# A change to a kernel

A Trainium2 kernel in raw Bass. Each change is traced through the code before it is run; then its result is given, and at the end why.

## The inputs

From the reference program:

~~~python
D_MODEL = 1024
BATCH = 1
SEQ = 512
DEPTH = 2
N_MIX_HEADS = 16
HEAD_DIM = D_MODEL // N_MIX_HEADS
N_HEADS_DIL = 6
DILATED_PAIRS = ((128, 1), (512, 4), (2048, 16))
N_HEADS_DIFF = 4
DIFF_QK_DIM = HEAD_DIM // 2
N_HEADS_SB = 6
D_MIX = (N_HEADS_DIL + N_HEADS_DIFF + N_HEADS_SB) * HEAD_DIM
IN_SIZES = (N_HEADS_DIL * HEAD_DIM,) * 3 + (N_HEADS_DIFF * 2 * DIFF_QK_DIM,) * 2 + (N_HEADS_DIFF * HEAD_DIM,) + (N_HEADS_SB * HEAD_DIM,) * 3
D_IN = sum(IN_SIZES)
D_FF = 2816
Q_BLOCK = 128
NORM_EPS = 1e-6
N_NORMS = 6
D_MIX_2 = D_MODEL
HG_WIDTH = D_MIX_2 // 2
HG_HEAD_DIM = 128
HG_HEADS = HG_WIDTH // HG_HEAD_DIM
HG_CHUNK = 64
NSA_WIDTH = D_MIX_2 - HG_WIDTH
NSA_HEAD_DIM = 64
NSA_HEADS = NSA_WIDTH // NSA_HEAD_DIM
NSA_KV_GROUPS = 2
NSA_HPG = NSA_HEADS // NSA_KV_GROUPS
CMP_BLOCK = 32
CMP_STRIDE = 16
CMP_HIDDEN = 128
SLC_BLOCK = 64
SLC_TOPK = 16
SLC_LOCAL = 2
WINDOW = 512
Q_BLOCK_2 = 64
N_BUCKETS = 32
MAX_DISTANCE = 128
ALPHA = (2.0 * DEPTH) ** 0.25
def setup_inputs(seed=0):
    out = dict(first_inputs(seed))
    for name, value in second_inputs(seed + 1).items():
        if name != "x":
            out[name + "_2"] = value
    return out
def setup_inputs(seed=0):
    import zlib
    import numpy as np
    out = dict(_drawn_inputs(seed))
    spreads = {}
    factors = {'diff_subln_gain': 3.321,
     'hg_lb_param_2': 4.544,
     'hg_norm_w_2': 8.0,
     'cmp_pos_k_2': 64.0,
     'cmp_pos_v_2': 47.011,
     'rel_bias_2': 8.0}
    for name, (base, spread) in spreads.items():
        noise = np.random.default_rng([zlib.crc32(name.encode()), seed]).standard_normal(out[name].shape)
        drawn = base * np.exp(spread * noise) if base else spread * noise
        out[name] = __import__('jax').numpy.asarray(drawn.astype(out[name].dtype))
    for name, factor in factors.items():
        out[name] = (out[name] * factor).astype(out[name].dtype)
    return out
~~~

## The kernel

This version passes the check below. Parts that the changes do not touch are left out, as marked.

~~~python
from contextlib import ExitStack
import math
import numpy as np
import concourse.bass as bass
from concourse import mybir
F32 = mybir.dt.float32
F32R = mybir.dt.float32r
BF16 = mybir.dt.bfloat16
ALU = mybir.AluOpType
ACT = mybir.ActivationFunctionType
AX_X = mybir.AxisListType.X
P = 128
S = 512
NT = S // P
D = 1024
KD = D // P
FF = 2816
KF = FF // P
DEPTH = 2
NSLOT = 2
WIDE = KD * P
# ... lines 22 to 29 left out
DH = 64
QA, KA, QB, KB, QC, KC = 0, 3, 6, 8, 10, 13
HG = 4
NSA = 8
LEVELS = 7
CMP_END = 31
NCMP = 31
VG = 280
VG_ROWS = (2, 2, 2, 2)
class Layout:
    def __init__(self, tensor, width):
        self.tensor, self.width, self.at = tensor, width, 0
# ... lines 42 to 48 left out
def build(nc, t):
    ctx = ExitStack()
    with ctx:
        def sb(name, shape, dt=F32):
            return ctx.enter_context(nc.sbuf_tensor(name, shape, dt))
        bank = [ctx.enter_context(nc.psum_tensor(f"bank{i}", [P, 512], F32)) for i in range(8)]
        base = -(-nc.sbuf_base // 64) * 64
        def at(name, floats, shape, dt=F32):
            n = int(np.prod(shape[1:])) * (2 if dt == BF16 else 4)
            assert base + 4 * floats + n <= nc.sbuf_usable_end, name
            return nc.alloc_sbuf_tensor_at(name, shape, dt, offset=base + 4 * floats)
        xT = at("xT", 0, [P, KD, S])
        yT = at("yT", 4096, [P, KD, S])
        hH = at("hH", 8192, [P, KD, S], F32R)
        hL = at("hL", 12288, [P, KD, S], F32R)
        ring = at("ring", 16384, [P, NSLOT, WIDE])
        wH = at("wH", 18432, [P, NSLOT, WIDE], F32R)
        wL = at("wL", 20480, [P, NSLOT, WIDE], F32R)
        work = at("work", 22528, [P, 3072])
        small = at("small", 25600, [P, 512])
        mats = at("mats", 26112, [P, 7, P])
        matsb = at("matsb", 27008, [P, 2, P], BF16)
# ... lines 71 to 76 stand in the diff
        mix = at("mix", M, [P, MW])
        projT = mix[:, 0:16 * S].rearrange("p (c s) -> p c s", c=16)
        nsem = {}
        def sem(name):
            nsem[name] = ctx.enter_context(nc.semaphore(name))
            return nsem[name]
        slot_in = [sem(f"slot_in{i}") for i in range(NSLOT)]
        w_hi = sem("w_hi")
        w_lo = sem("w_lo")
        slots_done = sem("slots_done")
# ... lines 87 to 91 left out
        h_hi = sem("h_hi")
# ... lines 93 to 95 left out
        g_free = sem("g_free")
# ... lines 97 to 103 left out
        h_ready = sem("h_ready")
        par_in = sem("par_in")
# ... lines 106 to 111 stand in the diff
        s_ready = sem("s_ready")
        p_max = sem("p_max")
# ... lines 114 to 134 left out
        w_in1 = sem("w_in1")
# ... lines 136 to 138 left out
        c_out = sem("c_out")
        c_done = sem("c_done")
# ... lines 141 to 169 left out
        gnext = small[:, 344:352]
# ... lines 171 to 173 left out
        onesD, blk64, negL, ident, negones = (mats[:, i, :] for i in (ONES, BLK, NEGL, IDENT, OFF))
        def slot_sem(eng, n, i=0, per=0):
# ... lines 176 to 183 stand in the diff
        def load(eng, n, src, width, i=0, per=0):
            if per or n >= NSLOT:
                eng.wait_ge(w_lo, i * per + (n - NSLOT + 1))
            eng.dma_start(ring[:, n % NSLOT, 0:width], src).then_inc(slot_in[n % NSLOT], 16)
        def stream(eng, layer, arr, first, count, n0, width):
            def src(k):
                return arr[bass.ds(layer, 1), bass.ds(k, 1), :, 0:width].rearrange("a b p n -> (a b p) n")
            head = max(0, NSLOT - n0)
            for k in range(head):
                load(eng, n0 + k, src(first + k), width)
            loops = (count - head) // NSLOT
            if loops:
                with eng.Fori(0, loops) as i:
                    for k in range(head, head + NSLOT):
                        load(eng, n0 + k, src(i * NSLOT + (first + k)), width, i, NSLOT)
            for k in range(head + loops * NSLOT, count):
                load(eng, n0 + k, src(first + k), width)
        def stream_down(eng, layer, arr, first, n0):
            with eng.Fori(0, KD // 2) as i:
                for k in range(6):
                    w = DOWN[k % 3] * P
                    load(eng, n0 + k, arr[bass.ds(layer, 1), bass.ds(i * 6 + (first + k), 1), :, 0:w]
                         .rearrange("a b p n -> (a b p) n"), w, i, 6)
        def hi(eng, n, width=WIDE, i=0, per=0):
# ... lines 208 to 223 stand in the diff
        def los(eng, a, b):
            for n in range(a, b):
                lo(eng, n, width(n))
        def add_squares(eng, r, m, i=0, per=0):
# ... lines 228 to 232 left out
            eng.tensor_tensor(acc, acc, sq[:, m % 2, :], ALU.add).then_inc(sq_used, 1)
        def sum_x_squares(eng, p):
            eng.wait_ge(xsq_ready, 8 * p + 8)
            eng.tensor_reduce(acc, yT[:, :, :].rearrange("p c s -> p s c"), AX_X, ALU.add).then_inc(xsq_summed, 1)
# ... lines 237 to 239 left out
        def pe_stat_in(eng, p, columns=False):
# ... lines 241 to 246 left out
        def act_root(eng, q, eps, on=6):
# ... lines 248 to 251 left out
            eng.activation(lnv, bank[on][:, :], ACT.Ln, bias=eps).then_inc(ln_ready, 1)
            eng.wait_ge(ln_ready, q + 1)
# ... lines 254 to 260 stand in the diff
                else:
                    eng.activation(hH[:, m, :], xT[:, m, :], ACT.Copy, scale=gains[:, m:m + 1]).then_inc(h_hi, 1)
                if squares:
                    eng.activation(yT[:, m, :], xT[:, m, :], ACT.Square).then_inc(xsq_ready, 1)
        def rest(eng, h0, m, gains):
            eng.wait_ge(h_hi, h0 + m + 1)
            if gains is None:
                eng.tensor_tensor(hL[:, m, :], xT[:, m, :], hH[:, m, :], ALU.subtract).then_inc(h_ready, 1)
            else:
                eng.scalar_tensor_tensor(hL[:, m, :], xT[:, m, :], gains[:, m:m + 1], hH[:, m, :],
                                         ALU.mult, ALU.subtract).then_inc(h_ready, 1)
# ... lines 272 to 276 left out
        def dve_post(eng, q, n, g, h0=None, gains=None):
            eng.wait_ge(rs_ready, q + 1)
            for m in range(KD + 2):
                if m < KD:
                    normed(eng, n, m, g)
                if m >= 2 and h0 is not None:
                    rest(eng, h0, m - 2, gains)
        def pool_post(eng, n):
# ... lines 285 to 309 stand in the diff
                pe_stat_in(eng, stat)
            slot(0, 1, 1)
            with eng.Fori(1, KF // 2) as i:
# ... lines 313 to 319 stand in the diff
                kc = 0
                for s, tiles_ in enumerate(DOWN):
                    n = n1 + 3 * m + s
                    landed(eng, n, i, 3 * per)
                    for b in range(tiles_):
                        if first and kc in (0, KF - 2, KF - 1):
                            eng.wait_ge(g_free, KF * (c + 1) + 2 - (2, 1, 0)[(0, KF - 2, KF - 1).index(kc)])
                        mm = product(eng, bank[4 + m % 2][:, :], n, b * P, (b + 1) * P,
                                     guH[:, kc, :], guL[:, kc, :], kc == 0, kc == KF - 1)
                        kc += 1
                    mm.then_inc(slots_done, 1)
# ... lines 331 to 345 left out
        def act_y(eng, r, n1, per_tile, m, i=0, per=0):
# ... lines 347 to 349 left out
        def dve_y(eng, r, m, i=0, per=0):
# ... lines 351 to 359 left out
        def act_silu(eng, c, n0, stat=None):
            def silu(k, i=0):
                if stat is None:
                    eng.wait_ge(g_free, i * 2 + (KF * c + k + 1))
                    eng.wait_ge(slots_done, i * 4 + (n0 + 2 * k + 1))
                    src = bank[k][:, :]
                else:
# ... lines 367 to 389 stand in the diff
            def pair(i, per):
                for m in range(2):
                    for s in range(3):
                        hi(eng, n1 + 3 * m + s + 2, WIDE, i, 3 * per)
# ... lines 394 to 413 left out
        def dve_ffn(eng, c, n0, scaled):
            steps = 3 if scaled else 2
            with eng.Fori(0, KF // 2) as i:
                for k in range(2):
# ... lines 418 to 423 left out
                    eng.wait_ge(slots_done, i * 4 + (n0 + 2 * k + 2))
# ... lines 425 to 429 left out
                    eng.wait_ge(silu_ready, i * 2 + (KF * c + k + 1))
# ... lines 431 to 433 left out
                    eng.wait_ge(gsteps, i * (2 * steps) + (g + 2))
                    eng.tensor_tensor(at_l, full, at_h, ALU.subtract).then_inc(g_free, 1)
# ... lines 436 to 454 stand in the diff
                    pe_stat_in(eng, stat, columns=True)
        def dve_proj_T(eng, n0, scales):
            for j, f in enumerate(scales):
                eng.wait_ge(slots_done, n0 + j + 1)
                eng.scalar_tensor_tensor(projT[:, j, :], bank[j % 3][:, :], f, rs,
                                         ALU.mult, ALU.mult).then_inc(tp_free, 1)
        def act_proj_T(eng, n0, a, z, place, scale, forget):
            for j in range(a, z):
# ... lines 463 to 470 stand in the diff
            for n in range(n0, n0 + slots):
                hi(eng, n, width(n))
        def pe_proj_N(eng, n0, banks, w=512, per=(2, 2, 2, 2), taken=None):
            kc = 0
            for s, count in enumerate(per):
# ... lines 476 to 482 stand in the diff
                            eng.wait_ge(vp_free, taken[tile])
                        x, y = (v[:, kc, tile * P:(tile + 1) * P] for v in (hH, hL))
                        eng.matmul(out, x, a, start=(kc == 0), stop=False)
                        eng.matmul(out, x, b, start=False, stop=False)
                        mm = eng.matmul(out, y, a, start=False, stop=(kc == KD - 1))
                    kc += 1
                mm.then_inc(slots_done, 1)
        def dve_proj_N(eng, n0, banks, dst, w=512, slots=4, scale=None):
            eng.wait_ge(slots_done, n0 + slots)
            for b in range(NT):
                if scale is None:
                    eng.tensor_copy(dst[:, b, :], bank[banks[b]][:, 0:w]).then_inc(vp_free, 1)
                else:
                    eng.tensor_scalar(dst[:, b, :], bank[banks[b]][:, 0:w], scale[:, b:b + 1], None,
                                      ALU.mult).then_inc(vp_free, 1)
# ... lines 498 to 502 left out
        PR = 8
        prob = [sc.take(S) for _ in range(PR // 2)]
        probT = sc.take(4 * S * 2).rearrange("p (b j s) -> p b j s", b=2, j=NT)
        stat = sc.take(64)
# ... lines 507 to 524 left out
        def operands(h, w):
            if h < DIL:
                lo = (h % 2) * DH
                return QA + h // 2, KA + h // 2, lo, lo + DH
            g = h - DIL
            lo = (g % 2) * DH + w * 32
            return QB + g // 2, KB + g // 2, lo, lo + 32
        def pe_soft(eng):
            eng.wait_ge(tp_free, 16)
            def scores(k):
                u, w = maps[k]
                h, i = units[u]
                q, kk, lo, hi = operands(h, w)
# ... lines 538 to 541 left out
            def turn(u):
# ... lines 543 to 549 left out
                for j in range(i + 1):
                    for k in ks:
                        mm = eng.matmul(bank[3 + u % 2][:, j * P:(j + 1) * P], prob[k % PR][:, j * P:(j + 1) * P],
# ... lines 553 to 672 left out
        def pe_stick(eng):
# ... lines 674 to 696 left out
            def pv(h):
# ... lines 698 to 701 left out
                for a in range(NT):
                    mm = eng.matmul(bank[7][lo:lo + DH, a * P:S], V1[:, a, 640 + h * DH:640 + (h + 1) * DH],
# ... lines 704 to 715 left out
        def dve_stick(eng):
# ... lines 717 to 720 left out
            for h in range(SB):
                eng.wait_ge(z_ready, h + 1)
                eng.wait_ge(z_ln, h + 1)
                for a in range(NT):
                    c0, c1 = zcols(a, a * P, S)
# ... lines 726 to 731 left out
        def act_stick(eng):
            def first(h):
# ... lines 734 to 736 left out
                for a in range(NT):
                    c0, c1 = zcols(a, a * P, S)
# ... lines 739 to 746 left out
            def weights(h):
# ... lines 748 to 750 left out
                for a in range(NT):
                    c0, c1 = zcols(a, a * P, S)
# ... lines 753 to 765 left out
        def pe_out(eng, n0, free):
            def col(m):
                free(eng, m)
                landed(eng, n0 + m)
                for kc in range(KD):
                    mm = product(eng, bank[4 + m % 2][:, :], n0 + m, kc * P, (kc + 1) * P,
                                 hH[:, kc, :], hL[:, kc, :], kc == 0, kc == KD - 1)
# ... lines 773 to 779 stand in the diff
            def clear(eng, quarter):
                for name in names[quarter::4]:
                    eng.sem_clear(nsem[name])
                for name in names[quarter::4]:
                    if name in found:
                        eng.sem_inc(nsem[name], found[name])
# ... lines 786 to 792 left out
            def _(dve):
                clear(dve, 2)
            @block.gpsimd
# ... lines 796 to 855 stand in the diff
        A, B = 2 * KF, 3 * KD
# ... lines 857 to 863 stand in the diff
            with nc.Block() as block:
                @block.sync
                def _(sp):
                    sp.dma_start(small[:, 0:48], of_layer(layer, "gains1")).then_inc(par_in, 16)
# ... lines 868 to 874 stand in the diff
                    sp.dma_start(tab1, t["table1"]).then_inc(tab_in, 16)
# ... lines 876 to 887 stand in the diff
                    pe_soft(pe)
                    pe_stick(pe)
                    pe.wait_ge(o_taken, 8)
                    pe.wait_ge(d_out, 4)
                    pe_out(pe, n_out, rms_free(1))
# ... lines 893 to 898 stand in the diff
                    act.wait_ge(par_in, 64)
                    act_split(act, 0, gcol[:, 16:24], True)
                    act_hi(act, n_in + 2, 2)
                    act_root(act, 2, EPS_RMS)
                    act.activation(rlog, bank[7][:, 0:NT], ACT.Ln, bias=EPS_RMS).then_inc(r_steps, 1)
                    act.wait_ge(r_steps, 1)
                    act.activation(rcol, rlog, ACT.Exp, scale=-0.5).then_inc(r_steps, 1)
# ... lines 906 to 910 left out
                    for m in range(KD):
                        act_y(act, 1, n_out, 1, m)
                        hi(act, n_out + m + 2)
                    act_root(act, 3, EPS_RMS)
# ... lines 915 to 920 stand in the diff
                    dve.wait_ge(par_in, 64)
                    dve.tensor_scalar(ghalf, gcol, 0.5, None, ALU.mult).then_inc(seq, 1)
# ... lines 923 to 925 left out
                    dve.tensor_reduce(lamtmp[:, 0:2], lamprod, AX_X, ALU.add).then_inc(seq, 1)
# ... lines 927 to 932 stand in the diff
                    sum_x_squares(dve, 1)
                    dve.wait_ge(rs_ready, 3)
                    dve_proj_T(dve, n_in, [-DH ** -0.5] * 3 + [1.0] * 3 + [-32 ** -0.5] * 2 + [1.0] * 2
# ... lines 936 to 940 left out
                    dve.tensor_tensor(lamtmp[:, 4:5], lamtmp[:, 3:4], lamtmp[:, 2:3], ALU.subtract).then_inc(seq, 1)
                    dve.wait_ge(seq, 5)
                    dve.tensor_scalar(negcol, lamtmp[:, 4:5], lam_in[:, 128:129], None, ALU.subtract).then_inc(seq, 1)
# ... lines 944 to 956 left out
                def _(pool):
                    pool_ffn(pool, n_ffn0)
                    pool_post(pool, 0)
                    los(pool, n_in + 2, n_out + 2)
                    pool_diff(pool)
                    los(pool, n_out + 2, n_ffn1 + 2)
# ... lines 963 to 968 stand in the diff
        yflat = yT[:, :, :].rearrange("p c s -> p (c s)")
        sc = Layout(mix, MW)
        sc.take(16 * S)
        forget_at = sc.at
        LF = sc.take(2048).rearrange("p (b n) -> p b n", b=NT)
        HV = sc.take(2048).rearrange("p (b n) -> p b n", b=NT)
# ... lines 975 to 982 left out
        vg = sc.take(NT * VG).rearrange("p (b n) -> p b n", b=NT)
# ... lines 984 to 993 left out
        sc.at = both_at
# ... lines 995 to 1001 left out
        ST = sc.take(512).rearrange("p (r s) -> p r s", r=4)
# ... lines 1003 to 1007 left out
        QI = yflat[:, 3584:4096].rearrange("p (r s) -> p r s", r=4)
# ... lines 1009 to 1152 left out
            def update(u):
                h, b = divmod(u, NT)
                if b == NT - 1:
                    return
                n = 3 * h + b
                if n:
                    eng.wait_ge(st_ready, n)
                eng.matmul(bank[7][:, 0:P], KDE[:, b, h * P:(h + 1) * P], HV[:, b, h * P:(h + 1) * P],
                           start=True, stop=True).then_inc(u_ready, 1)
# ... lines 1162 to 1289 left out
        sc.at = both_at
# ... lines 1291 to 1401 left out
        def act_nsa(eng):
# ... lines 1403 to 1415 left out
            for u in range(NU + 2):
                if u < NU:
                    i = u % NT
                    for w in range(3):
# ... lines 1420 to 1422 left out
                        eng.activation(p3[u % 3][:, w, 0:m], p3[u % 3][:, w, 0:m], ACT.Exp, scale=-1.0,
                                       bias=st3[:, a:a + 1], accum_out=st3[:, 16 + a:17 + a]).then_inc(p_exp, 1)
# ... lines 1425 to 1430 left out
        def dve_sum(eng, q, n1, per_tile, m, i=0, per=0):
# ... lines 1432 to 1437 left out
        def add_output(eng, q, m, i=0, per=0):
# ... lines 1439 to 1452 left out
        def dve_ln(eng, q, g, h0=None):
            eng.wait_ge(stat_ready, q + 1)
            for m in range(KD):
                eng.tensor_tensor(yT[:, m, :], yT[:, m, :], bank[6][:, :], ALU.subtract).then_inc(c_ready, 1)
            dve_post(eng, q, 8 * q, g, h0)
        def pool_ln(eng, q, b):
            for m in range(KD):
                eng.wait_ge(t_ready, 8 * q + m + 1)
                eng.tensor_scalar(xT[:, m, :], tmp[:, m % 2, :], b[:, m:m + 1], None, ALU.add).then_inc(x_ready, 1)
# ... lines 1462 to 1465 left out
                eng.activation(sq[:, m % 2, :], yT[:, m, :], ACT.Square).then_inc(sq_ready, 1)
            act_root(eng, q, EPS_LN, 7)
# ... lines 1468 to 1474 stand in the diff
                @block.sync
                def _(sp):
                    sp.dma_start(par, of_layer(layer, "par2")).then_inc(par_in, 16)
                    sp.dma_start(small[:, 0:32], of_layer(layer, "ln2")).then_inc(par_in, 16)
                    sp.dma_start(flags, of_layer(layer, "flags")).then_inc(par_in, 16)
# ... lines 1480 to 1486 stand in the diff
                    stream(sp, layer, t["w8_2"], 5, 19, n_in2 + 5, WIDE)
                    for k, c in enumerate(VG_ROWS):
# ... lines 1489 to 1509 stand in the diff
                    pe_hgrn_keys(pe)
                    pe_hgrn(pe)
                    pe_nsa(pe)
                    pe.wait_ge(o_taken, 4)
                    pe.wait_ge(hmix, 12)
                    pe_out(pe, n_out2, ln_free(0))
# ... lines 1516 to 1521 stand in the diff
                    def place(j):
                        return KCM + j if j < 4 else j - 4
                    def scale(p):
                        return -DH ** -0.5 if NQ <= p < NQ + 4 else 1.0
# ... lines 1526 to 1530 left out
                    for h in range(HG):
                        act.activation(projT[:, HGT + h, :], projT[:, HGT + h, :], ACT.Silu).then_inc(silu_g, 1)
# ... lines 1533 to 1535 left out
                    act.activation(gate, vg[:, :, 256:280], ACT.Exp, scale=-1.0).then_inc(gate_ready, 1)
# ... lines 1537 to 1539 left out
                    for m in range(KD):
                        hi(act, n_out2 + m + 2)
                    act_ln(act, 0)
                    act_split(act, 0, None, False)
                    act_silu(act, 0, n_ffn2)
# ... lines 1545 to 1559 stand in the diff
                    dve_nsa(dve)
                    for m in range(KD):
                        dve_sum(dve, 0, n_out2, 1, m)
# ... lines 1563 to 1571 left out
                    dve_sum(dve, 1, n_ffn2 + A, 3, KD - 1)
                    add_output(dve, 1, KD - 1)
# ... lines 1574 to 1585 stand in the diff
            @block.sync
            def _(sp):
                sp.dma_start(t["out"], xT[:, :, :]).then_inc(io, 16)
                sp.wait_ge(io, 16)
def alibi(n):
    return 2.0 ** (-8.0 * np.arange(1, n + 1, dtype=np.float32) / np.float32(n))
def constants():
# ... lines 1593 to 1601 left out
    mats = np.zeros((7, P, P), np.float32)
    mats[0] = -1.0
    mats[1] = 1.0 / D
    mats[2] = (j // DH == k // DH) / DH
    mats[3] = -1.0 * (j >= k)
    mats[4] = np.eye(P)
    mats[5] = j > k
    mats[6] = np.where(j >= k, -BIG, 0.0)
# ... lines 1610 to 1629 left out
def laid_out(x, norm_gains, w_ffn_gate, w_ffn_up, w_ffn_down, w_in, w_out, diff_lambda, diff_subln_gain, **second):
# ... lines 1631 to 1649 left out
    tail = np.array(init, np.float32).reshape(DEPTH, 1, 1)
    a["lam"] = np.broadcast_to(np.concatenate([lam, tail], 2), (DEPTH, P, 129))
    gain = np.concatenate([diff_subln_gain] * 2, 1)[:, :, None]
# ... lines 1653 to 1661 stand in the diff
    nf = np.maximum(n, 1).astype(np.float32)
    large = exact + (np.log(nf / np.float32(exact)) / np.float32(math.log(128 / exact)) * np.float32(16)).astype(np.int32)
    return np.where(n < exact, np.maximum(n, 0), np.minimum(large, 31))
def constants_2():
    x = np.arange(640)
    dist = S - 1 - x
    onehot = np.zeros((33, 640), np.float32)
    seen = dist >= 0
    onehot[bucket(dist)[seen], x[seen]] = -1.0
# ... lines 1671 to 1682 left out
def laid_out_2(a, w_in_2, hg_lb_param_2, hg_norm_w_2, cmp_pos_k_2, cmp_w1_k_2, cmp_w2_k_2, cmp_pos_v_2,
# ... lines 1684 to 1690 left out
    w8, w11, vg, w1, par = [], [], [], {"k": [], "v": []}, []
    ln = []
    order = [h * DH + g * 4 * DH + d for h in range(4) for g in range(2) for d in range(DH)]
    for l in range(DEPTH):
        c = np.cumsum([0, 512, 512, 512, 512, 512] + [128] * 6 + [24])
        hq, hf, hi, hg, nq, kc, vc, ks, vs, kw, vw, gt = (w_in_2[l][:, c[i]:c[i + 1]] for i in range(12))
        turned = np.concatenate([hq, hg, nq[:, order]], 1)
# ... lines 1698 to 1706 left out
        ln.append(np.concatenate([by_partition(v[l]) for v in (ln1_g_2, ln1_b_2, ln2_g_2, ln2_b_2)], 1))
# ... lines 1708 to 1714 left out
def kernel(**inputs):
# ... lines 1716 to 1722 left out
    t["bias"] = nc.dram_tensor("bias", (P, NSA, S), F32).ap()
# ... lines 1724 to 1728 left out
~~~

## The check

Each version is built for the chip and then run in the instruction-level simulator with its race detector on. The run must end, and the outputs must be finite and agree with the reference within bounds. A version can fail by a data race, a semaphore race, a deadlock, NaN or inf, wrong values, a read of memory that it has not written, or a refusal by the build. The simulator fills memory that was never written with NaN and refuses most reads of bytes that still belong to an earlier tile.

## Change 1, to the kernel above

~~~diff
--- before.py
+++ after.py
@@ -71,6 +71,8 @@
         M = 27136
         guH = at("guH", M, [P, KF, S], F32R)
         guL = at("guL", M + KF * S, [P, KF, S], F32R)
+        spareH = at("spareH", M + (2 * KF - 4) * S, [P, WIDE], F32R)
+        spareL = at("spareL", M + (2 * KF - 2) * S, [P, WIDE], F32R)
         gfull = at("gfull", M + 2 * KF * S, [P, 2, S])
         MW = ((nc.sbuf_usable_end - base) // 4 - M - S) // 16 * 16
         acc = at("acc", M + MW, [P, S])[:, :]
@@ -106,6 +108,8 @@
         par_ready = sem("par_ready")
         seq = sem("seq")
         io = sem("io")
+        x_in = [sem(f"x_in{i}") for i in range(4)]
+        bias_out = ctx.enter_context(nc.semaphore("bias_out"))
         r_steps = sem("r_steps")
         tp_free = sem("tp_free")
         vp_free = sem("vp_free")
@@ -176,8 +180,13 @@
             eng.wait_ge(slot_in[n % NSLOT], i * (16 * per // NSLOT) + 16 * (n // NSLOT + 1))
         def landed(eng, n, i=0, per=0):
             eng.wait_ge(w_lo, i * per + (n + 1))
-        def product(eng, out, n, c0, c1, hi, lo, first, last):
-            a, b = wH[:, n % NSLOT, c0:c1], wL[:, n % NSLOT, c0:c1]
+        spares = set()
+        def parts_of(n, per=0):
+            if per == 0 and n in spares:
+                return spareH[:, :], spareL[:, :]
+            return wH[:, n % NSLOT, :], wL[:, n % NSLOT, :]
+        def product(eng, out, n, c0, c1, hi, lo, first, last, per=0):
+            a, b = (v[:, c0:c1] for v in parts_of(n, per))
             eng.matmul(out, a, hi, start=first, stop=False)
             eng.matmul(out, a, lo, start=False, stop=False)
             return eng.matmul(out, b, hi, start=False, stop=last)
@@ -208,16 +217,17 @@
             if n >= total_slots[0]:
                 return
             slot_sem(eng, n, i, per)
-            if per or n >= NSLOT:
+            if per or (n >= NSLOT and n not in spares):
                 eng.wait_ge(slots_done, i * per + (n - NSLOT + 1))
-            eng.activation(wH[:, n % NSLOT, 0:width], ring[:, n % NSLOT, 0:width], ACT.Copy).then_inc(w_hi, 1)
+            eng.activation(parts_of(n, per)[0][:, 0:width], ring[:, n % NSLOT, 0:width], ACT.Copy).then_inc(w_hi, 1)
         def lo(eng, n, width=WIDE, i=0, per=0):
             if n >= total_slots[0]:
                 return
             eng.wait_ge(w_hi, i * per + (n + 1))
-            eng.tensor_tensor(wL[:, n % NSLOT, 0:width], ring[:, n % NSLOT, 0:width],
-                              wH[:, n % NSLOT, 0:width], ALU.subtract).then_inc(w_lo, 1)
-        total_slots = [2]
+            h, l = parts_of(n, per)
+            eng.tensor_tensor(l[:, 0:width], ring[:, n % NSLOT, 0:width], h[:, 0:width],
+                              ALU.subtract).then_inc(w_lo, 1)
+        total_slots = [3]
         widths = []
         def width(n):
             return widths[n] if n < len(widths) else WIDE
@@ -254,7 +264,9 @@
             eng.activation(rs, lnv, ACT.Exp, scale=-0.5).then_inc(rs_ready, 1)
         def act_split(eng, xr, gains, squares):
             for m in range(KD):
-                if xr is not None:
+                if xr is None:
+                    eng.wait_ge(x_in[m // 2], 16 if m // 2 else 32)
+                else:
                     eng.wait_ge(x_ready, xr + m + 1)
                 if gains is None:
                     eng.activation(hH[:, m, :], xT[:, m, :], ACT.Copy).then_inc(h_hi, 1)
@@ -285,25 +297,26 @@
             for m in range(KD):
                 eng.wait_ge(t_ready, n + m + 1)
                 eng.tensor_tensor(xT[:, m, :], xT[:, m, :], tmp[:, m % 2, :], ALU.add).then_inc(x_ready, 1)
-        def pair_of(eng, n, out0, out1, h0):
+        def pair_of(eng, n, h0, banks=(0, 2)):
             landed(eng, n + 1)
             for kc in range(KD):
                 eng.wait_ge(h_ready, h0 + kc + 1)
-                for u, out in enumerate((out0, out1)):
+                for u, out in enumerate(bank[b][:, :] for b in banks):
                     mm = product(eng, out, n + u, kc * P, (kc + 1) * P, hH[:, kc, :], hL[:, kc, :],
                                  kc == 0, kc == KD - 1)
                     if kc == KD - 1:
                         mm.then_inc(slots_done, 1)
         def pe_ffn(eng, c, n0, h0, free, stat=None):
-            def slot(i, k, u):
+            def slot(i, k, u, per=0):
                 n = n0 + 2 * k + u
                 landed(eng, n, i, 4)
                 for kc in range(KD):
                     mm = product(eng, bank[k + 2 * u][:, :], n, kc * P, (kc + 1) * P,
-                                 hH[:, kc, :], hL[:, kc, :], kc == 0, kc == KD - 1)
+                                 hH[:, kc, :], hL[:, kc, :], kc == 0, kc == KD - 1, per)
                 mm.then_inc(slots_done, 1)
-            eng.wait_ge(g_free, KF * c + 1)
-            pair_of(eng, n0, bank[0][:, :], bank[2][:, :], h0)
+            if n0:
+                eng.wait_ge(g_free, KF * c + 1)
+                pair_of(eng, n0, h0)
             eng.wait_ge(g_free, KF * c + 2)
             slot(0, 1, 0)
             if stat is not None:
@@ -313,7 +326,7 @@
                 for k in range(2):
                     eng.wait_ge(g_free, i * 2 + (KF * c + k + 1))
                     for u in range(2):
-                        slot(i, k, u)
+                        slot(i, k, u, 4)
             n1 = n0 + 2 * KF
             def down(m, i=0, per=0, first=False):
                 free(eng, m, i, per)
@@ -367,23 +380,25 @@
                     eng.wait_ge(g_scaled, i * 2 + (KF * c + k + 1))
                     src = tmp[:, k, :]
                 eng.activation(tmp[:, k, :], src, ACT.Silu).then_inc(silu_ready, 1)
+            if n0:
+                hi(eng, n0 + 2)
+            hi(eng, n0 + 3)
             if stat is not None:
-                hi(eng, n0 + 2)
-                hi(eng, n0 + 3)
                 act_root(eng, stat, EPS_RMS)
             eng.preload_act_table(ACT.Silu)
-            if stat is not None:
-                for k in range(2):
-                    silu(k)
-                    hi(eng, n0 + 4 + k)
-            with eng.Fori(0 if stat is None else 1, KF // 2) as i:
+            for k in range(2):
+                silu(k)
+                hi(eng, n0 + 4 + k)
+            with eng.Fori(1, KF // 2) as i:
                 for k in range(2):
                     silu(k, i)
                     hi(eng, n0 + 2 * k + 2, WIDE, i, 4)
                     hi(eng, n0 + 2 * k + 3, WIDE, i, 4)
             eng.preload_act_table_set(EXP_LN)
         def pool_silu(eng, n0):
-            with eng.Fori(0, KF // 2) as i:
+            for k in range(0 if n0 else 1, 4):
+                lo(eng, n0 + 2 + k)
+            with eng.Fori(1, KF // 2) as i:
                 for k in range(4):
                     lo(eng, n0 + 2 + k, WIDE, i, 4)
         def act_down(eng, n1, take):
@@ -436,19 +451,20 @@
         gcol = small[:, 0:48]
         ghalf = small[:, 48:96]
         N_IN = 24
+        T_BANKS = (0, 2)
         V_BANKS = ((3, 4, 5, 6), (7, 3, 4, 5))
         def pe_proj_T(eng, n0, a, z, banks, h0=None, stat=None):
             j = a
             if h0 is not None:
-                pair_of(eng, n0, bank[0][:, :], bank[1][:, :], h0)
+                pair_of(eng, n0, h0, banks[0:2])
                 j = a + 2
             for j in range(j, z):
-                if j >= banks:
-                    eng.wait_ge(tp_free, j - banks + 1)
+                if j >= len(banks):
+                    eng.wait_ge(tp_free, j - len(banks) + 1)
                 n = n0 + j - a
                 landed(eng, n)
                 for kc in range(KD):
-                    mm = product(eng, bank[j % banks][:, :], n, kc * P, (kc + 1) * P,
+                    mm = product(eng, bank[banks[j % len(banks)]][:, :], n, kc * P, (kc + 1) * P,
                                  hH[:, kc, :], hL[:, kc, :], kc == 0, kc == KD - 1)
                 mm.then_inc(slots_done, 1)
                 if stat is not None and j == 2:
@@ -463,8 +479,9 @@
                 n = n0 + j - a
                 eng.wait_ge(slots_done, n + 1)
                 p = place(j)
-                eng.activation(projT[:, p, :], bank[j % 2][:, :], ACT.Copy, scale=scale(p)).then_inc(tp_free, 1)
-                hi(eng, n + 2, width(n + 2))
+                eng.activation(projT[:, p, :], bank[T_BANKS[j % 2]][:, :], ACT.Copy, scale=scale(p)).then_inc(tp_free, 1)
+                if n:
+                    hi(eng, n + 2, width(n + 2))
                 if forget:
                     act_forget(eng, j - a)
         def act_hi(eng, n0, slots):
@@ -476,7 +493,7 @@
                 n = n0 + s
                 landed(eng, n)
                 for k in range(count):
-                    a, b = (v[:, n % NSLOT, k * w:(k + 1) * w] for v in (wH, wL))
+                    a, b = (v[:, k * w:(k + 1) * w] for v in parts_of(n))
                     for tile in range(NT):
                         out = bank[banks[tile]][:, 0:w]
                         if taken and kc == 0:
@@ -773,7 +790,7 @@
                 mm.then_inc(slots_done, 1)
             for m in range(KD):
                 col(m)
-        found = {"slot_in0": 16, "slot_in1": 16, "w_hi": 2, "w_lo": 2, "h_hi": KD, "h_ready": KD,
+        found = {"slot_in0": 32, "slot_in1": 32, "w_hi": 3, "w_lo": 3, "slots_done": 2, "h_hi": KD, "h_ready": KD,
                  "xsq_ready": KD, "g_free": 2, "sq_used": 2, "y_done": 2}
         def start_layer(block):
             names = list(nsem)
@@ -796,60 +813,65 @@
             def _(pool):
                 clear(pool, 3)
         onehot, rb, rows8, flip = mix[0:33, 0:640], mix[0:33, 640:648], mix[0:8, 648:1288], mix[:, 1288:1288 + P]
-        turned, biases = (mix[:, a:a + NSA * S].rearrange("p (h s) -> p h s", h=NSA) for a in (1536, 1536 + NSA * S))
+        turned, biases = (mix[:, a:a + NSA * S].rearrange("p (h s) -> p h s", h=NSA) for a in (1536, 16384))
+        spares.add(2)
         with nc.Block() as block:
             @block.sync
             def _(sp):
-                sp.dma_start(gnext, t["gfirst"]).then_inc(io, 16)
-                sp.dma_start(xT[:, :, :], t["xT"]).then_inc(io, 16)
-                for n in range(2):
-                    load(sp, n, t["first"][n, :, :], WIDE)
-                sp.dma_start(mats[:, :, :], t["mats"]).then_inc(par_in, 16)
                 sp.dma_start(onehot, t["onehot"]).then_inc(tab_in, 16)
                 sp.dma_start(rb[0:32, :], t["rel_bias"]).then_inc(tab_in, 16)
                 sp.dma_start(rb[32:33, :], t["one8"]).then_inc(tab_in, 16)
                 sp.dma_start(flip, t["flip"]).then_inc(tab_in, 16)
+                sp.dma_start(gnext, t["gfirst"]).then_inc(x_in[0], 16)
+                for m in range(4):
+                    sp.dma_start(xT[:, 2 * m:2 * m + 2, :], t["xT"][:, 2 * m:2 * m + 2, :]).then_inc(x_in[m], 16)
+                    if m < 2:
+                        load(sp, m, t["first"][m, :, :], WIDE)
                 sp.wait_ge(c_done, 2)
                 sp.dma_start(t["spread"], rows8).then_inc(w_in1, 16)
+                for n in range(2, 4):
+                    load(sp, n, t["first"][n, :, :], WIDE)
+                sp.dma_start(mats[:, :, :], t["mats"]).then_inc(par_in, 16)
                 sp.wait_ge(w_in1, 16)
                 sp.dma_start(turned, bass.AP(tensor=t["spread"].tensor, offset=0,
                                              ap=[[1, P], [640, NSA], [1, S]])).then_inc(w_in1, 16)
                 sp.wait_ge(c_done, 2 + NSA)
-                sp.dma_start(t["bias"], biases).then_inc(w_in1, 16)
-                sp.wait_ge(w_in1, 48)
+                sp.dma_start(t["bias"], biases).then_inc(bias_out, 16)
+                slot_sem(sp, 3)
             @block.tensor
             def _(pe):
                 pe.wait_ge(tab_in, 64)
                 for n, c in enumerate((0, 320)):
-                    pe.matmul(bank[n][0:8, 0:320], rb, onehot[:, c:c + 320], start=True, stop=True).then_inc(c_out, 1)
+                    pe.matmul(bank[4 + n][0:8, 0:320], rb, onehot[:, c:c + 320], start=True, stop=True).then_inc(c_out, 1)
+                pair_of(pe, 0, 0)
                 pe.wait_ge(w_in1, 32)
                 for h in range(NSA):
-                    pe.matmul(bank[2 + h % 2][:, :], flip, turned[:, h, :], start=True, stop=True).then_inc(c_out, 1)
+                    pe.matmul(bank[6 + h % 2][:, :], flip, turned[:, h, :], start=True, stop=True).then_inc(c_out, 1)
                     if h < NSA - 1:
                         pe.wait_ge(c_done, 2 + h)
             @block.scalar
             def _(act):
                 act.preload_act_table_set(EXP_LN)
-                act.wait_ge(io, 32)
-                act_split(act, None, gnext, True)
                 hi(act, 0)
                 hi(act, 1)
+                act_split(act, None, gnext, True)
+                hi(act, 2)
             @block.vector
             def _(dve):
+                for n, c in enumerate((0, 320)):
+                    dve.wait_ge(c_out, n + 1)
+                    dve.tensor_copy(rows8[:, c:c + 320], bank[4 + n][0:8, 0:320]).then_inc(c_done, 1)
                 for m in range(KD):
                     rest(dve, 0, m, gnext)
-                for n, c in enumerate((0, 320)):
-                    dve.wait_ge(c_out, n + 1)
-                    dve.tensor_copy(rows8[:, c:c + 320], bank[n][0:8, 0:320]).then_inc(c_done, 1)
                 for h in range(NSA):
                     dve.wait_ge(c_out, 2 + h + 1)
-                    dve.tensor_copy(biases[:, h, :], bank[2 + h % 2][:, :]).then_inc(c_done, 1)
+                    dve.tensor_copy(biases[:, h, :], bank[6 + h % 2][:, :]).then_inc(c_done, 1)
                 dve.wait_ge(par_in, 16)
                 dve.tensor_copy(matsb[:, 0, :], ident)
                 dve.tensor_copy(matsb[:, 1, :], mats[:, MASK, :])
             @block.gpsimd
             def _(pool):
-                los(pool, 0, 2)
+                los(pool, 0, 3)
         with nc.Block() as block:
             start_layer(block)
         FFN_SLOTS = 2 * KF + 3 * KD
@@ -857,7 +879,9 @@
         n_ffn0, n_in = 0, FFN_SLOTS
         n_out = n_in + N_IN
         n_ffn1 = n_out + KD
-        total_slots[0] = n_ffn1 + FFN_SLOTS + 2
+        n_next = n_ffn1 + FFN_SLOTS
+        total_slots[0] = n_next + 3
+        spares.update((2, n_in + 2, n_ffn1 + 2, n_next + 2))
         def of_layer(layer, name):
             return t[name][bass.ds(layer, 1), :, :].rearrange("a p n -> (a p) n")
         with nc.Fori(0, DEPTH) as layer:
@@ -868,7 +892,7 @@
                     sp.dma_start(small[:, 98:100], of_layer(layer, "subg")).then_inc(par_in, 16)
                     sp.dma_start(lam_in[:, 0:129], of_layer(layer, "lam")).then_inc(par_in, 16)
                     sp.dma_start(gnext, of_layer(layer, "gnext")).then_inc(par_in, 16)
-                    stream(sp, layer, t["w8_1"], 2, A - 2, n_ffn0 + 2, WIDE)
+                    stream(sp, layer, t["w8_1"], 4, A - 4, n_ffn0 + 4, WIDE)
                     stream_down(sp, layer, t["down_1"], 0, n_ffn0 + A)
                     stream(sp, layer, t["w8_1"], A, 4, n_in, WIDE)
                     sp.wait_ge(slots_done, n_in)
@@ -876,12 +900,13 @@
                     stream(sp, layer, t["w8_1"], A + 4, N_IN + KD - 4, n_in + 4, WIDE)
                     stream(sp, layer, t["w8_1"], A + N_IN + KD, A, n_ffn1, WIDE)
                     stream_down(sp, layer, t["down_1"], B, n_ffn1 + A)
-                    stream(sp, layer, t["next_1"], 0, 2, n_ffn1 + A + B, WIDE)
+                    stream(sp, layer, t["next_1"], 0, 4, n_next, WIDE)
+                    slot_sem(sp, n_next + 3)
                 @block.tensor
                 def _(pe):
                     pe_ffn(pe, 0, n_ffn0, 0, rms_free(0), stat=0)
                     pe_stat_out(pe, 0)
-                    pe_proj_T(pe, n_in, 0, 16, 3, h0=8, stat=1)
+                    pe_proj_T(pe, n_in, 0, 16, (0, 1, 2), h0=8, stat=1)
                     pe.wait_ge(r_steps, 1)
                     pe_proj_N(pe, n_in + 16, V_BANKS[0])
                     pe_proj_N(pe, n_in + 20, V_BANKS[1], taken=(1, 1, 2, 3))
@@ -893,6 +918,7 @@
                     pe_stat_out(pe, 1)
                     pe_ffn(pe, 1, n_ffn1, 16, rms_free(2), stat=2)
                     pe_stat_out(pe, 2)
+                    pair_of(pe, n_next, 24)
                 @block.scalar
                 def _(act):
                     act_ffn(act, 0, 0, n_ffn0, 0)
@@ -915,6 +941,7 @@
                     act_split(act, 8, gcol[:, 32:40], True)
                     act_ffn(act, 1, 2, n_ffn1, 4)
                     act_split(act, 16, gnext, True)
+                    hi(act, n_next + 2)
                 @block.vector
                 def _(dve):
                     sum_x_squares(dve, 0)
@@ -927,6 +954,7 @@
                     dve.tensor_scalar(subg, subg, small[:, 99:100], None, ALU.mult).then_inc(seq, 1)
                     dve.wait_ge(seq, 4)
                     dve.wait_ge(rs_ready, 1)
+                    dve.wait_ge(bias_out, 16)
                     dve_ffn(dve, 0, n_ffn0, True)
                     dve_ys(dve, 0)
                     dve_post(dve, 1, 0, ghalf[:, 8:16], 8, gcol[:, 16:24])
@@ -963,6 +991,7 @@
                     pool_post(pool, 8)
                     pool_ffn(pool, n_ffn1)
                     pool_post(pool, 16)
+                    lo(pool, n_next + 2)
             with nc.Block() as block:
                 start_layer(block)
         HQ, HGT, NQ, KCM, VCM, KSL, KWI = 0, 4, 8, 12, 13, 14, 15
@@ -1468,7 +1497,10 @@
         n_in2, n_vg = 0, 24
         n_out2 = n_vg + len(VG_ROWS)
         n_ffn2 = n_out2 + KD
-        total_slots[0] = n_ffn2 + FFN_SLOTS + 2
+        n_next2 = n_ffn2 + FFN_SLOTS
+        total_slots[0] = n_next2 + 3
+        spares.clear()
+        spares.update((2, n_ffn2 + 2, n_next2 + 2))
         widths += [WIDE] * n_vg + [c * VG for c in VG_ROWS]
         with nc.Fori(0, DEPTH) as layer:
             with nc.Block() as block:
@@ -1480,7 +1512,6 @@
                     sp.dma_start(T2[:, 2:4, :], of_layer(layer, "lbp")).then_inc(par_in, 16)
                     sp.dma_start(mix[:, forget_at + 4096:forget_at + 6144], t["table2"]).then_inc(par_in, 16)
                     sp.dma_start(valid, t["valid"]).then_inc(par_in, 16)
-                    stream(sp, layer, t["w8_2"], 2, 2, n_in2 + 2, WIDE)
                     sp.dma_start(w1k, of_layer(layer, "w1k")).then_inc(w_in1, 16)
                     stream(sp, layer, t["w8_2"], 4, 1, n_in2 + 4, WIDE)
                     sp.dma_start(w1v, of_layer(layer, "w1v")).then_inc(w_in1, 16)
@@ -1489,21 +1520,23 @@
                         load(sp, n_vg + k, t["vg_2"][bass.ds(layer, 1), k, :, 0:c * VG].rearrange("a p n -> (a p) n"), c * VG)
                     stream(sp, layer, t["w8_2"], 24, 2, n_out2, WIDE)
                     sp.wait_ge(ho_ready, HU)
+                    sp.wait_ge(bias_out, 16)
                     sp.dma_start(tab2, t["bias"]).then_inc(tab_in, 16)
                     stream(sp, layer, t["w8_2"], 26, KD - 2 + A, n_out2 + 2, WIDE)
                     stream_down(sp, layer, t["down_2"], 0, n_ffn2 + A)
-                    stream(sp, layer, t["next_2"], 0, 2, n_ffn2 + A + B, WIDE)
+                    stream(sp, layer, t["next_2"], 0, 4, n_next2, WIDE)
+                    slot_sem(sp, n_next2 + 3)
                 @block.tensor
                 def _(pe):
-                    pe_proj_T(pe, n_in2, 0, 4, 2, h0=0)
-                    pe_proj_N(pe, n_in2 + 4, (2, 3, 4, 5))
+                    pe_proj_T(pe, n_in2 + 2, 2, 4, T_BANKS)
+                    pe_proj_N(pe, n_in2 + 4, (1, 3, 4, 5))
                     pe_compress(pe)
-                    pe_proj_T(pe, n_in2 + 8, 4, 16, 2)
+                    pe_proj_T(pe, n_in2 + 8, 4, 16, T_BANKS)
                     pe.wait_ge(vp_free, 4)
-                    pe_proj_N(pe, n_in2 + 20, (2, 3, 4, 5))
+                    pe_proj_N(pe, n_in2 + 20, (1, 3, 4, 5))
                     pe.wait_ge(tp_free, 16)
                     pe.wait_ge(c_done, 2)
-                    pe_proj_N(pe, n_vg, (6, 7, 0, 1), VG, VG_ROWS)
+                    pe_proj_N(pe, n_vg, (6, 7, 0, 2), VG, VG_ROWS)
                     pe.wait_ge(vp_free, 12)
                     pe.wait_ge(c_done, 2)
                     pe.wait_ge(par_in, 96)
@@ -1516,6 +1549,7 @@
                     pe_layer_norm(pe, 0)
                     pe_ffn(pe, 0, n_ffn2, 8, ln_free(1))
                     pe_layer_norm(pe, 1)
+                    pair_of(pe, n_next2, 16)
                 @block.scalar
                 def _(act):
                     act.preload_act_table_set(EXP_LN)
@@ -1545,15 +1579,16 @@
                     act_down(act, n_ffn2 + A, lambda m, i, per: None)
                     act_ln(act, 1)
                     act_split(act, 8, None, False)
+                    hi(act, n_next2 + 2)
                 @block.vector
                 def _(dve):
                     dve.wait_ge(par_in, 96)
                     dve_windows(dve)
-                    dve_proj_N(dve, n_in2 + 4, (2, 3, 4, 5), LF)
+                    dve_proj_N(dve, n_in2 + 4, (1, 3, 4, 5), LF)
                     dve_compress(dve)
                     dve_forget(dve)
-                    dve_proj_N(dve, n_in2 + 20, (2, 3, 4, 5), HV)
-                    dve_proj_N(dve, n_vg, (6, 7, 0, 1), vg, VG, len(VG_ROWS))
+                    dve_proj_N(dve, n_in2 + 20, (1, 3, 4, 5), HV)
+                    dve_proj_N(dve, n_vg, (6, 7, 0, 2), vg, VG, len(VG_ROWS))
                     dve_gates(dve)
                     dve_hgrn_keys(dve)
                     dve_hgrn(dve)
@@ -1574,12 +1609,13 @@
                     dve_ln(dve, 1, g2, 16)
                 @block.gpsimd
                 def _(pool):
-                    los(pool, 2, n_out2 + 2)
+                    los(pool, 3, n_out2 + 2)
                     pool_hgrn(pool)
                     los(pool, n_out2 + 2, n_ffn2 + 2)
                     pool_ln(pool, 0, b1)
                     pool_ffn(pool, n_ffn2)
                     pool_ln(pool, 1, b2)
+                    lo(pool, n_next2 + 2)
             with nc.Block() as block:
                 start_layer(block)
         with nc.Block() as block:
@@ -1653,9 +1689,9 @@
     keep = np.broadcast_to(np.array([1.0 - i for i in init], np.float32).reshape(DEPTH, 1, 1), (DEPTH, P, 1))
     a["subg"] = np.concatenate([gain, keep], 2)
     laid_out_2(a, **second)
-    a["first"] = a["w8_1"][0, 0:2]
-    a["next_1"] = np.stack([a["w8_1"][l, 0:2] for l in range(1, DEPTH)] + [a["w8_2"][0, 0:2]])
-    a["next_2"] = np.stack([a["w8_2"][l, 0:2] for l in range(1, DEPTH)] + [a["w8_2"][0, 0:2]])
+    a["first"] = a["w8_1"][0, 0:4]
+    a["next_1"] = np.stack([a["w8_1"][l, 0:4] for l in range(1, DEPTH)] + [a["w8_2"][0, 0:4]])
+    a["next_2"] = np.stack([a["w8_2"][l, 0:4] for l in range(1, DEPTH)] + [a["w8_2"][0, 0:4]])
     return {k: np.ascontiguousarray(v) for k, v in a.items()}
 def bucket(n):
     exact = 16
~~~

### Trace

1. Hunks in order.
- `spareH` lies at mix floats 40·512 = 20480..21504 and `spareL` at 21504..22528. These are guL chunks 18-19 and 20-21.
- New semaphores: `x_in[0..3]` (in `nsem`) and `bias_out` (outside it).
- `parts_of` and `product` choose the spare when `per == 0 and n in spares`. `hi` drops the `slots_done` wait for spares. `total_slots=[3]`.
- `act_split` waits `x_in` when `xr is None`. `pair_of` takes a bank list. `pe_ffn` skips the pair when n0 is 0.
- `act_silu` and `pool_silu` peel trip 0.
- `T_BANKS=(0,2)`. The N-projection banks become (1,3,4,5) and the vg banks (6,7,0,2).
- `found` is raised. The setup block is reordered: `biases` at 16384, banks 4-7 for the tables, and the first pair multiplied there.
- Both layer loops end with `pair_of` on the next layer's first two slots and a split of the third. The arrays `first`, `next_1` and `next_2` hold four slots.

2. Spare bytes in setup. `turned` is 1536..5632, `biases` is 16384..20480, and `flip` ends at 1416. `spareH` starts at 20480, so it touches `biases` without overlap. `gfull` starts at M+22528, where `spareL` ends. The F32R dtype matches wH and wL.

3. Setup order, tested for a cycle. SP issues the tables, gnext, the x chunks and slots 0 and 1, then waits `c_done` 2. PE does the two row matmuls after `tab_in` 64. DVE copies them before its `rest` loop, so `c_done` reaches 2 without needing x. `load(2)` waits `w_lo` 1 and `load(3)` waits `w_lo` 2; these need only `hi(0)`, `hi(1)`, `lo(0)` and `lo(1)`. `hi(2)` waits `slot_in0` 32, from loads 0 and 2. PE `pair_of(pe,0,0)` needs `w_lo` 2 and `h_ready` 8, then `w_in1` 32. No edge turns back.

4. x arrival. Chunk 0 and gnext share `x_in[0]`, with the wait at 32, the full sum of both; the others wait 16. The Trainium skill's DMA page says an intermediate value tells nothing, and here only totals are used. `slot_in0` for slot 0 waits 16; could load 2 supply part of it? Load 2 is issued only after `w_lo` 1, which follows that wait.

5. PSUM in setup. The rows use banks 4 and 5, the pair 0 and 2, the flips 6 and 7. Flip h=2 reuses bank 6 after PE waited `c_done` 3, which is row copies 2 plus bias copy 0. The last, h=7, follows `c_done` 8, so copy 5 on bank 7 is done.

6. `found` against the state at setup's end. Loads 0-3 give each `slot_in` 32; `w_hi` and `w_lo` are 3; the pair gives `slots_done` 2; `h_hi`, `h_ready` and `xsq_ready` are 8. All match. SP closes slot 3 with `slot_sem(sp, 3)`, waiting 32 on `slot_in1`, so no load is in flight at the clear. Bases: n_next = 68+24+8+68 = 168 and n_next2 = 24+4+8+68 = 104, both even, so ring parity carries over.

7. The bias store outlives the setup block. It reads guL chunks 10-17. Who writes those first? `dve_ffn`, after `dve.wait_ge(bias_out, 16)`. `bias_out` is not in `names`, so no clear can meet the late increment. The reload `tab2` waits `bias_out` 16 on SP, which orders the DRAM read too.

8. First layer, FFN 0 (n0=0). PE skips the pair; its sums stay in banks 0 and 2, and `slots_done` is 2. `slot(0,1,0)` reads n=2 from the spare with `w_lo` 3 already found, into bank 1. `hi(3)` waits `slots_done` 2. Pool starts at k=1, so `lo(3)`, `lo(4)`, `lo(5)`; then the loop from i=1 begins at 6. ACT gives 3, 4, 5, then 6..9 for i=1. The last trip, i=10, ends at 45, which is A+1. SP streams from 4: first wait `w_lo` 3, found. The slot-4 wait is 16·3 = 48, on top of 32. In the loop per=4 keeps n0+2 out of the spare for both writer and reader.

9. Does guL chunk 18 overwrite the spare too early? It is produced in trip i=9, where DVE waits `slots_done` 36+n0+2 or more, far beyond slot n0+2. Chunks 20 and 21 come later.

10. `hi(n_in+2)`, `hi(n_ffn1+2)` and `hi(n_next+2)` have no `slots_done` wait; could PE still be reading guL or mixer data there? Each comes after an `act_split` that waited `x_ready`, which needs the output tiles of the preceding down or out product. PE has therefore finished those reads. The later reader waits `w_lo` through `landed`.

11. Static `n` colliding with a spare by accident: down slots of FFN 0 run 44..67, against spares 2 and 70. FFN 1 runs n_ffn1+44..n_next-1, against n_ffn1+2 and n_next+2. `act_down` splits at most n1+21+2+2 = n_next+1. `total_slots = n_next+3` admits exactly n_next+2.

12. End of layer. `pair_of(pe, n_next, 24)` needs `w_lo` n_next+2 and `h_ready` 32. Loads n_next+2 and n_next+3 wait `w_lo` n_next+1 and n_next+2. Banks 0 and 2 were read by the FFN before the down product ended, and the stats use 6. In the second loop, `pair_of(pe, n_next2, 16)` matches `dve_ln(dve, 1, g2, 16)`.

13. Second loop's projections. The pair left T tiles 0 and 1 in banks 0 and 2, and ACT reads `T_BANKS[j%2]`. For n=0 it skips `hi(2)`, already split; n=1 does `hi(3)`. PE continues at j=2, slot 2, from the spare into bank 0 after `tp_free` 1; Pool starts at 3. The N banks (1,3,4,5) are disjoint from 0 and 2. The vg product on 0 and 2 follows `tp_free` 16. Loads resume at 4 and the removed loads of 2 and 3 were made by the previous layer.

14. FFN 2 (stat None, n0 = 36). `hi(38)` goes to the spare, `hi(39)` waits `slots_done` 38; silu(0), `hi(40)` waiting 39, silu(1), `hi(41)`. Pool gives 38..41, and both loops then begin at 42. PE slot 38 needs `w_lo` 39, then slot 39 needs 40, which `hi(39)` allows. No cycle.

15. What remains open: the addresses of `tab1`, `w1k`, `w1v`, `T2` and the window buffers are in lines left out. They could meet floats 20480..22528 while slot n_in+2, or slot 2 of a second-loop layer, waits there. The banks of `pe_compress` are also unseen. Nothing printed puts any of them on those bytes: table2 covers 12288..14336 and projT ends at 8192.

16. Weighing. No printed line fails. The riskiest new access is the spare held across the layer boundary inside mix. Its FFN overwrite is closed by the `slots_done` wait in `dve_ffn`, and its first write by `act_split`'s `x_ready` wait. The bias store is closed by `bias_out`. A pass is forecast; if not, an overlap of the spare with unseen mixer buffers, a data race, is likeliest.

Verdict before the run: it passes the check (chance of passing: 80 in 100).

### Result

The version passed the check.

## Why change 1 passed

A near version failed with a semaphore race:

~~~text
SemaphoreRace: Activation (I-189) waits for semaphore $126 io >= 64, which can be met by SP (I-79) (incremented it to 64) and also by SP (I-84) (incremented it to 144): on hardware the wait may pass after either.
~~~

From that version to this one:

~~~diff
--- before.py
+++ after.py
@@ -109,4 +109,5 @@
         seq = sem("seq")
         io = sem("io")
+        x_in = [sem(f"x_in{i}") for i in range(4)]
         bias_out = ctx.enter_context(nc.semaphore("bias_out"))
         r_steps = sem("r_steps")
@@ -265,5 +266,5 @@
             for m in range(KD):
                 if xr is None:
-                    eng.wait_ge(io, 16 * (m + 2))
+                    eng.wait_ge(x_in[m // 2], 16 if m // 2 else 32)
                 else:
                     eng.wait_ge(x_ready, xr + m + 1)
@@ -822,7 +823,7 @@
                 sp.dma_start(rb[32:33, :], t["one8"]).then_inc(tab_in, 16)
                 sp.dma_start(flip, t["flip"]).then_inc(tab_in, 16)
-                sp.dma_start(gnext, t["gfirst"]).then_inc(io, 16)
-                for m in range(KD):
-                    sp.dma_start(xT[:, m, :], t["xT"][:, m, :]).then_inc(io, 16)
+                sp.dma_start(gnext, t["gfirst"]).then_inc(x_in[0], 16)
+                for m in range(4):
+                    sp.dma_start(xT[:, 2 * m:2 * m + 2, :], t["xT"][:, 2 * m:2 * m + 2, :]).then_inc(x_in[m], 16)
                     if m < 2:
                         load(sp, m, t["first"][m, :, :], WIDE)
~~~

The easiest place to break was the arrival of `xT`, which is now split up so that `act_split` can start early. What keeps it right is `eng.wait_ge(x_in[m // 2], 16 if m // 2 else 32)`. `gnext` and the first chunk pair add 16 each to `x_in[0]`, and the wait asks for both; the other three semaphores each have one transfer, and the wait asks for its 16. Every wait is for the whole of what setup adds to its semaphore.

The near version put nine transfers on `io`: `gnext` and eight chunks, 9 × 16 = 144. Its wait `16 * (m + 2)` is 64 at m = 2, meant for `gnext` and chunks 0 to 2. The message names that wait, an increment to 64 and one to 144. Issue order on SP does not order completions, so increments of later chunks could fill the count while chunk 2 is still landing.

The rule comes from the message and from the Trainium skill's DMA page: with transfers in flight together on one semaphore, an intermediate total does not tell which bytes have landed. That page reports stale reads from such sharing on trn2; this kernel's near version on a chip is not run.

The trace in hindsight. The forecast was right. Step 4 decided it: `x_in[0]` at 32 is the full sum, the others wait for a single transfer, and "here only totals are used". Step 16 ranked the spare as the riskiest new access, but the near run failed at x arrival.

Step 6 gives a reason that does not speak of load 2: "waiting 32 on `slot_in1`, so no load is in flight". `slot_in1` counts loads 1 and 3 only; load 2 is covered by `hi(act, 2)`, which waits for `slot_in0` at 32. The conclusion stands.

Step 15 left open unseen mixer buffers and the `pe_compress` banks; the simulator reported no conflict there. The addresses remain unprinted.

To carry over. When one DMA load is split into chunks so that a consumer can start early, check that each wait counts every transfer on its semaphore that is ordered neither after the wait nor after the transfers it counts; a running count of unordered transfers on one shared semaphore does not name the chunk that landed.
